# Stick-breaking attention logits: how the causal mask is applied to the far-block scores in PSUM

A Trainium2 kernel in Tile, reviewed for correctness before it was run.

## The reference

~~~python
import math
import jax, jax.numpy as jnp
from jax import lax
import numpy as np
D_MODEL = 1024
BATCH = 1
SEQ = 256
DEPTH = 4
CHUNK = 64
N_MIXERS = 3
N_RET = (DEPTH + 2) // 3
N_CONV = (DEPTH + 1) // 3
N_SB = DEPTH // 3
RET_HEADS = 4
RET_DK = D_MODEL // RET_HEADS
RET_DV = 2 * D_MODEL // RET_HEADS
ROPE_BASE = 10000.0
CONV_WIDTH = 31
SB_HEADS = 16
SB_DH = D_MODEL // SB_HEADS
SB_BLOCK = 128
D_FF = 4 * D_MODEL
EPS = 1e-6
kernel_name = "hybrid_ret_conv_stickbreak_trunk"
def rms_norm(x, w):
    xf = x.astype(jnp.float32)
    y = xf * lax.rsqrt(jnp.mean(xf * xf, axis=-1, keepdims=True) + EPS)
    return (y * w.astype(jnp.float32)).astype(x.dtype)
def layer_norm(x, w, b):
    xf = x.astype(jnp.float32)
    mu = jnp.mean(xf, axis=-1, keepdims=True)
    var = jnp.mean(jnp.square(xf - mu), axis=-1, keepdims=True)
    y = (xf - mu) * lax.rsqrt(var + EPS)
    return y * w.astype(jnp.float32) + b.astype(jnp.float32)
def apply_rotary(t, seq_len):
    half = t.shape[-1] // 2
    inv_freq = ROPE_BASE ** (-jnp.arange(half, dtype=jnp.float32) / half)
    ang = jnp.arange(seq_len, dtype=jnp.float32)[:, None] * inv_freq[None, :]
    cos = jnp.cos(ang)[:, None, :]
    sin = jnp.sin(ang)[:, None, :]
    t1, t2 = t[..., :half], t[..., half:]
    return jnp.concatenate([t1 * cos - t2 * sin, t1 * sin + t2 * cos], axis=-1)
def retention_chunkwise(q, k, v):
    b, s, h, _ = q.shape
    n = s // CHUNK
    def to_chunks(t):
        return t.reshape(b, n, CHUNK, h, -1).transpose(1, 0, 3, 2, 4)
    log_g = jnp.log(1.0 - jnp.exp2(-5.0 - jnp.arange(h, dtype=jnp.float32)))
    idx = jnp.arange(CHUNK, dtype=jnp.float32)
    intra_decay = jnp.exp(log_g[:, None, None] * jnp.abs(idx[:, None] - idx[None, :]))
    q_decay = jnp.exp(log_g[:, None] * (idx + 1.0))[..., None]
    k_decay = jnp.exp(log_g[:, None] * (CHUNK - 1.0 - idx))[..., None]
    chunk_decay = jnp.exp(log_g * CHUNK)[:, None, None]
    def step(state, inp):
        qc, kc, vc = inp
        scores = jnp.einsum('bhcd,bhsd->bhcs', qc, kc) * intra_decay
        out = (jnp.einsum('bhcs,bhse->bhce', scores, vc)
               + jnp.einsum('bhcd,bhde->bhce', qc * q_decay, state))
        state = state * chunk_decay + jnp.einsum('bhsd,bhse->bhde', kc * k_decay, vc)
        return state, out
    state0 = jnp.zeros((b, h, q.shape[-1], v.shape[-1]), jnp.float32)
    _, out = lax.scan(step, state0, (to_chunks(q), to_chunks(k), to_chunks(v)))
    return out.transpose(1, 0, 3, 2, 4).reshape(b, s, h, -1)
def retention_mixer(xn, w_in, q_gain, k_gain, gn_w, gn_b, w_out):
    b, s, _ = xn.shape
    proj = xn @ w_in
    q, k, v, g = jnp.split(proj, [D_MODEL, 2 * D_MODEL, 4 * D_MODEL], axis=-1)
    q = rms_norm(q.reshape(b, s, RET_HEADS, RET_DK), q_gain).astype(jnp.float32)
    k = rms_norm(k.reshape(b, s, RET_HEADS, RET_DK), k_gain).astype(jnp.float32)
    v = v.reshape(b, s, RET_HEADS, RET_DV).astype(jnp.float32)
    q = apply_rotary(q, s)
    k = apply_rotary(k, s) * (RET_DK ** -0.5)
    y = retention_chunkwise(q, k, v)
    mu = jnp.mean(y, axis=-1, keepdims=True)
    var = jnp.mean(jnp.square(y - mu), axis=-1, keepdims=True)
    y = (y - mu) * lax.rsqrt(var + EPS)
    y = y * gn_w.astype(jnp.float32).reshape(RET_HEADS, RET_DV) + gn_b.astype(jnp.float32).reshape(RET_HEADS, RET_DV)
    y = y.reshape(b, s, 2 * D_MODEL).astype(xn.dtype)
    return (jax.nn.silu(g) * y) @ w_out
def conformer_conv_mixer(xn, pw1_w, pw1_b, dw_w, dw_b, ln_w, ln_b, pw2_w, pw2_b):
    h = xn @ pw1_w + pw1_b
    a, gate = jnp.split(h, 2, axis=-1)
    h = a * jax.nn.sigmoid(gate)
    h = lax.conv_general_dilated(
        h, dw_w[:, None, :].astype(h.dtype), window_strides=(1,),
        padding=[(CONV_WIDTH - 1, 0)],
        dimension_numbers=('NWC', 'WIO', 'NWC'),
        feature_group_count=D_MODEL) + dw_b
    h = layer_norm(h, ln_w, ln_b)
    h = jax.nn.silu(h).astype(xn.dtype)
    return h @ pw2_w + pw2_b
def stick_breaking_mixer(xn, w_in, q_gain, k_gain, w_out):
    b, s, _ = xn.shape
    proj = xn @ w_in
    q, k, v = jnp.split(proj, 3, axis=-1)
    q = rms_norm(q.reshape(b, s, SB_HEADS, SB_DH), q_gain).astype(jnp.float32).transpose(0, 2, 1, 3)
    k = rms_norm(k.reshape(b, s, SB_HEADS, SB_DH), k_gain).astype(jnp.float32).transpose(0, 2, 1, 3)
    v = v.reshape(b, s, SB_HEADS, SB_DH).astype(jnp.float32).transpose(0, 2, 1, 3)
    scale = SB_DH ** -0.5
    outs = []
    for b0 in range(0, s, SB_BLOCK):
        kend = b0 + SB_BLOCK
        z = jnp.einsum('bhqd,bhkd->bhqk', q[:, :, b0:kend], k[:, :, :kend]) * scale
        t_idx = b0 + jnp.arange(SB_BLOCK)
        s_idx = jnp.arange(kend)
        mask = s_idx[None, :] < t_idx[:, None]
        log_1mb = jnp.where(mask, jax.nn.log_sigmoid(-z), 0.0)
        log_w = jax.nn.log_sigmoid(z) + lax.cumsum(log_1mb, axis=3, reverse=True) - log_1mb
        a = jnp.where(mask, jnp.exp(log_w), 0.0)
        outs.append(jnp.einsum('bhqk,bhkd->bhqd', a, v[:, :, :kend]))
    y = jnp.concatenate(outs, axis=2).transpose(0, 2, 1, 3).reshape(b, s, D_MODEL).astype(xn.dtype)
    return y @ w_out
def squared_relu_mlp(xn, w1, w2):
    h = jax.nn.relu(xn @ w1)
    return (h * h) @ w2
def setup_inputs(seed: int = 0) -> dict:
    key = jax.random.key(seed)
    ks = iter(jax.random.split(key, 32))
    f32 = jnp.float32
    def nrm(shape, scale):
        return jax.random.normal(next(ks), shape, f32) * scale
    def gain(shape):
        return 1.0 + 0.02 * jax.random.normal(next(ks), shape, f32)
    D = D_MODEL
    return {
        "x": jax.random.normal(next(ks), (BATCH, SEQ, D), f32),
        "norm_mix": gain((DEPTH, D)),
        "norm_ffn": gain((DEPTH, D)),
        "ret_w_in": nrm((N_RET, D, 6 * D), D ** -0.5),
        "ret_q_norm": gain((N_RET, RET_DK)),
        "ret_k_norm": gain((N_RET, RET_DK)),
        "ret_gn_w": gain((N_RET, 2 * D)),
        "ret_gn_b": nrm((N_RET, 2 * D), 0.01),
        "ret_w_out": nrm((N_RET, 2 * D, D), (2 * D) ** -0.5),
        "conv_pw1_w": nrm((N_CONV, D, 2 * D), D ** -0.5),
        "conv_pw1_b": nrm((N_CONV, 2 * D), 0.01),
        "conv_dw_w": nrm((N_CONV, CONV_WIDTH, D), CONV_WIDTH ** -0.5),
        "conv_dw_b": nrm((N_CONV, D), 0.01),
        "conv_ln_w": gain((N_CONV, D)),
        "conv_ln_b": nrm((N_CONV, D), 0.01),
        "conv_pw2_w": nrm((N_CONV, D, D), D ** -0.5),
        "conv_pw2_b": nrm((N_CONV, D), 0.01),
        "sb_w_in": nrm((N_SB, D, 3 * D), D ** -0.5),
        "sb_q_norm": gain((N_SB, SB_DH)),
        "sb_k_norm": gain((N_SB, SB_DH)),
        "sb_w_out": nrm((N_SB, D, D), D ** -0.5),
        "ffn_w1": nrm((DEPTH, D, D_FF), D ** -0.5),
        "ffn_w2": nrm((DEPTH, D_FF, D), D_FF ** -0.5),
        "final_norm": gain((D,)),
    }
def reference(x, norm_mix, norm_ffn,
              ret_w_in, ret_q_norm, ret_k_norm, ret_gn_w, ret_gn_b, ret_w_out,
              conv_pw1_w, conv_pw1_b, conv_dw_w, conv_dw_b, conv_ln_w, conv_ln_b, conv_pw2_w, conv_pw2_b,
              sb_w_in, sb_q_norm, sb_k_norm, sb_w_out,
              ffn_w1, ffn_w2, final_norm):
    for i in range(DEPTH):
        kind = i % N_MIXERS
        j = i // N_MIXERS
        h = rms_norm(x, norm_mix[i])
        if kind == 0:
            m = retention_mixer(h, ret_w_in[j], ret_q_norm[j], ret_k_norm[j],
                                ret_gn_w[j], ret_gn_b[j], ret_w_out[j])
        elif kind == 1:
            m = conformer_conv_mixer(h, conv_pw1_w[j], conv_pw1_b[j], conv_dw_w[j], conv_dw_b[j],
                                     conv_ln_w[j], conv_ln_b[j], conv_pw2_w[j], conv_pw2_b[j])
        else:
            m = stick_breaking_mixer(h, sb_w_in[j], sb_q_norm[j], sb_k_norm[j], sb_w_out[j])
        x = x + m
        x = x + squared_relu_mlp(rms_norm(x, norm_ffn[i]), ffn_w1[i], ffn_w2[i])
    return rms_norm(x, final_norm)
_drawn_inputs = setup_inputs
def setup_inputs(seed=0):
    import zlib
    import numpy as np
    out = dict(_drawn_inputs(seed))
    spreads = {}
    factors = {'ret_q_norm': 3.941,
     'ret_k_norm': 3.81,
     'ret_gn_w': 3.886,
     'ret_gn_b': 7.832,
     'conv_pw1_b': 8.0,
     'conv_dw_b': 5.859,
     'conv_ln_w': 5.426,
     'conv_ln_b': 8.0,
     'conv_pw2_b': 7.444,
     'sb_q_norm': 28.374,
     'sb_k_norm': 27.884,
     'final_norm': 8.431}
    for name, (base, spread) in spreads.items():
        noise = np.random.default_rng([zlib.crc32(name.encode()), seed]).standard_normal(out[name].shape)
        drawn = base * np.exp(spread * noise) if base else spread * noise
        out[name] = __import__('jax').numpy.asarray(drawn.astype(out[name].dtype))
    for name, factor in factors.items():
        out[name] = (out[name] * factor).astype(out[name].dtype)
    return out
~~~

## The kernel before

This version passed the check below.

Parts that the change does not touch are left out, as marked.

~~~python
import numpy as np
from contextlib import ExitStack
import concourse.bass as bass
import concourse.tile as tile
from concourse import mybir
from concourse._compat import with_exitstack
F32 = mybir.dt.float32
F32R = mybir.dt.float32r
I32 = mybir.dt.int32
AF = mybir.ActivationFunctionType
ALU = mybir.AluOpType
AX = mybir.AxisListType
P = 128
D = 1024
S = 256
DFF = 4096
DEPTH = 4
NM = 3
RH = 4
DK = 256
DV = 512
CH = 64
CW = 31
SH = 16
DH = 64
EPS = 1e-6
DST = 6
SB_ORDER = (
# ... lines 29 to 33 left out
PET = (2, 3, 4, 5, 6, 7)
DVT = (0, 1, 7)
NG = 8
HW = S + NG - 1
HL = S + CW
RAWW = 8 * HW
MANUAL = {mybir.EngineType.DVE, mybir.EngineType.PE, mybir.EngineType.Pool, mybir.EngineType.Activation}
NEG = -1e30
# ... lines 42 to 83 left out
PLAN = _plan()
NUNIT = len(PLAN)
UPC = 2
NCHUNK = NUNIT // UPC
# ... lines 88 to 124 left out
PCOL, NPCOL = _param_cols()
# ... lines 126 to 159 left out
def _const_cols():
    off, cols = 0, {}
    for key, n in [
        ("id", P), ("neg", P), ("U", P), ("m1", P), ("sc", 4), ("o32", 32), ("id32", 32), ("sel", 4),
        ("cos", S), ("sin", S), ("D", RH * 384),
    ]:
# ... lines 166 to 168 left out
CCOL, NCCOL = _const_cols()
def _consts():
# ... lines 171 to 174 left out
    put("id", np.eye(P))
    put("neg", np.where(r[:, None] >= r[None, :], NEG, 0.0))
    put("U", np.where(r[:, None] >= r[None, :], -1.0, 0.0))
    put("m1", np.full((P, P), -1.0))
    put("o32", np.full((P, 32), 1 / DK))
    put("id32", np.tile(np.eye(32), (4, 1)))
    put("sel", (r[:, None] // 32 == np.arange(4)[None, :]) / 32)
    put("sc", np.tile(np.array([[1 / 1024, 1 / 512, 1 / 256, 1 / 128]]), (P, 1)))
# ... lines 183 to 195 left out
    return out
def v3(ap, a, b):
    return ap.rearrange("p (a b) -> p a b", a=a, b=b)
class Trunk:
    def __init__(self, ctx, tc, xT, w, prm, cst, out):
        self.tc, self.nc = tc, tc.nc
        self.w_d, self.out_d, self.x_d = w, out, xT
        pool = lambda name, bufs, **k: ctx.enter_context(tc.tile_pool(name=name, bufs=bufs, **k))
# ... lines 204 to 219 left out
        self.prm0 = self.cp.tile([P, NP0], F32, name="prm0", tag="prm0")
        self.prm = self.cp.tile([P, NPCOL - NP0], F32, name="prm", tag="prm")
        self.cst = self.cp.tile([P, NCCOL], F32, name="cst", tag="cst")
        self.rawt = self.raw.tile([P, RAWW], F32, name="raw0", tag="raw")
        self.raw1 = self.raw.tile([P, RAWW], F32, name="raw1", tag="raw")
        self.ones = self.cp.tile([P, 512], mybir.dt.bfloat16, name="ones", tag="ones")
# ... lines 226 to 228 left out
        for p in range(4):
            t = self.cp.tile([P, 512], F32, name=f"x{p}", tag=f"x{p}")
# ... lines 231 to 257 left out
    def acc(self):
        return self.acc_p.tile([P, 512], F32, name=self.nm("acc"), tag="acc")
    def mis(self):
        return self.mis_p.tile([P, 512], F32, name=self.nm("mis"), tag="mis")
    def bigt(self, dt=F32):
        return self.big.tile([P, 512], dt, name=self.nm("big"), tag="big")
    def tmp(self, n=512, dt=F32):
        return self.t2.tile([P, 512], dt, name=self.nm("t2"), tag="t2")[:, :n]
    def col(self, n, tag):
        return self.colp.tile([P, n], F32, name=self.nm(tag), tag=tag)
    def unit(self, key):
# ... lines 269 to 271 left out
        if o == 0 and self.un:
            self.rawt = self.raw1
            if self.un > UPC:
                self.rawt = self.raw.tile([P, RAWW], F32, name=self.nm("raw"), tag="raw")
# ... lines 276 to 284 left out
        hi = self.wp.tile([P, 1024], F32R, name=self.nm("wh"), tag="wh")
        lo = self.wp.tile([P, 1024], F32R, name=self.nm("wl"), tag="wl")
# ... lines 287 to 326 left out
    def bcast(self, cols, tag, bufs=2):
        nc = self.nc
        ps = self.mis()
        for t in range(2):
            nc.tensor.matmul(
                ps[:, t * P : (t + 1) * P], cols[:, t : t + 1].to_broadcast([P, P]), self.id, start=True, stop=True
            )
        b = self.bc.tile([P, S], F32, name=self.nm(tag), tag=tag, bufs=bufs)
        nc.scalar.copy(b, ps[:, :S])
        return b
    def bcast_1(self, c, out):
        nc = self.nc
        ps = self.mis()
        nc.tensor.matmul(ps[:, :P], c.to_broadcast([P, P]), self.id, start=True, stop=True)
        nc.scalar.copy(out, ps[:, :P])
    def b2(self, b):
        return b.unsqueeze(1).to_broadcast([P, 2, S])
    def norm_begin(self):
        self.z = [None] * 8
        self.sq = None
    def norm_pair(self, p, wkey, wo, sq=True):
        nc = self.nc
        x = self.x[p]
        if wkey is not None:
            for j in range(2):
                s = slice(j * S, (j + 1) * S)
                wc = self.p(wkey, wo + 2 * p + j)
                z = self.zp.tile([P, 512], F32R, name=self.nm("z"), tag=f"z{2 * p + j}")
# ... lines 355 to 388 left out
    def mm_b(self, ps, w, acts, k0, first, last, before=None):
        nc = self.nc
        wh, wl = v3(w[0], 4, 256), v3(w[1], 4, 256)
        for kk in range(4):
            if before is not None:
# ... lines 394 to 405 left out
    def mm_n(self, ps, w, acts, k0, first, last, ms):
        nc = self.nc
        wh, wl = v3(w[0], 4, 256), v3(w[1], 4, 256)
        kw = dict(skip_group_check=True)
        for kk in range(4):
# ... lines 411 to 417 left out
    def mm_w(self, ps, w, acts, k0, first, last):
        nc = self.nc
        wh, wl = v3(w[0], 4, 256), v3(w[1], 4, 256)
        kw = dict(skip_group_check=True)
        for kk in range(4):
# ... lines 423 to 448 left out
    def pairs_qk(self, name, l, c0):
# ... lines 450 to 452 left out
        for kb in range(4):
            w = self.unit((name, l, "qk", kb, c0))
            wh, wl = v3(w[0], 2, 512), v3(w[1], 2, 512)
            for kk, e in ((0, 0), (0, 1), (1, 0), (1, 1)) if kb < 3 else ((0, 0), (1, 0), (0, 1), (1, 1)):
                k = kb * 2 + kk
# ... lines 458 to 475 left out
    def ffn(self, i, nxt):
# ... lines 477 to 480 left out
        for p in range(16):
# ... lines 482 to 487 left out
            if last:
                nc.vector.scalar_tensor_tensor(
                    out=v3(t, 2, S), in0=v3(ps, 2, S), scalar=0.0, in1=self.b2(rb), op0=ALU.max, op1=ALU.mult
                )
            else:
# ... lines 493 to 502 left out
        for p in range(4):
# ... lines 504 to 510 left out
            else:
                t = self.tmp()
                nc.vector.tensor_mul(v3(t, 2, S), v3(ps, 2, S), self.b2(rb))
                nc.vector.tensor_add(self.x[p], self.x[p], t)
                self.norm_pair(p, *nxt)
# ... lines 516 to 597 left out
    def retention(self, j, nxt):
# ... lines 599 to 604 left out
        for h in range(RH):
            for isk in range(2):
# ... lines 607 to 630 left out
                mc, ms = self.tmp(), self.tmp()
                nc.vector.tensor_mul(v3(mc, 2, S), v3(g, 2, S), cosb)
                nc.vector.tensor_mul(v3(ms, 2, S), v3(g, 2, S), sinb)
                o = self.bigt()
                nc.vector.tensor_sub(o[:, :S], mc[:, :S], ms[:, S:])
# ... lines 636 to 705 left out
        for h in range(RH):
# ... lines 707 to 728 left out
            m = self.col(2, "vm2")
            fh = v3(fq, 2, 4)[:, :, h]
            nc.vector.tensor_mul(m, vr[:, :2], v3(fq2, 2, 4)[:, :, h])
            nc.vector.tensor_scalar(out=m, in0=m, scalar1=EPS, scalar2=None, op0=ALU.add)
            rs = self.rsqrt(m, 2, "v")
            G = self.col(2, "G")
            nc.vector.tensor_mul(G, rs, fh)
            sg = []
            for p in range(2):
                ps = self.pair_b("ret_w_in", j, 4 * D + h * DV + p * 256, self.zs)
                t = self.tmp()
                nc.vector.tensor_mul(v3(t, 2, S), v3(ps, 2, S), self.b2(rb))
                s = self.bigt()
                nc.scalar.activation(out=s, in_=t, func=AF.Silu)
# ... lines 743 to 745 left out
            for e in range(2):
                u = self.tmp()
                nc.vector.tensor_mul(v3(u, 2, S), v3(yb[e], 2, S), self.b2(Gb))
                a = self.tmp()
                for f in range(2):
# ... lines 751 to 778 left out
    def mm_a(self, ps, w, kb):
        nc = self.nc
        wh, wl = v3(w[0], 2, 512), v3(w[1], 2, 512)
        for kk in range(2):
            k = kb * 2 + kk
# ... lines 784 to 790 left out
    def conv(self, j, nxt):
# ... lines 792 to 796 left out
        for i, d in enumerate(PET):
            strip[d] = []
            for b in range(NG // 4):
                o = self.bigt()
                nc.gpsimd.tensor_mul(
                    v3(o, 16, 32), self.c("id32", 32).unsqueeze(1).to_broadcast([P, 16, 32]),
                    self.p("dwp", (i * NG + b * 4) * 4, 16).unsqueeze(2).to_broadcast([P, 16, 32]),
                )
                strip[d].append(o)
        def spread(d):
            rows = self.dram.tile([2, 4, 32, HL], F32, name=self.nm("hd"), tag="hd")
            for i in range(2):
                nc.sync.dma_start(rows[i].rearrange("j c u -> (j c) u"), hc[d + i][:, :HL])
            t = self.raw.tile([P, RAWW], F32, name=self.nm("raw"), tag="raw")
            for s in range(4):
                last = nc.sync.dma_start(
                    v3(t[32 * s : 32 * s + 32], 8, HW),
                    rows.rearrange("i j c u -> c (i j) u")[:, :, NG * s : NG * s + HW],
                )
# ... lines 816 to 818 left out
        def gate_in(p, pg):
            u, sg = self.tmp(), self.tmp()
            nc.vector.tensor_mul(v3(u, 2, S), v3(pg, 2, S), self.b2(rb))
            for f in range(2):
                s = slice(f * S, (f + 1) * S)
                nc.scalar.activation(out=sg[:, s], in_=u[:, s], func=AF.Sigmoid, bias=self.p("pw1b", 8 + 2 * p + f))
            return sg
        def glu(p, pa, sg):
            va = self.tmp()
            nc.vector.tensor_mul(v3(va, 2, S), v3(pa, 2, S), self.b2(rb))
            for f in range(2):
                s = slice(f * S, (f + 1) * S)
# ... lines 831 to 878 left out
        def tap_pool(t, w, a, first=False, bias=False, h=None):
            pr = a if first else self.prp.tile([P, S], F32, name=self.nm("pr"), tag="pr")[:, : a.shape[1]]
# ... lines 881 to 893 left out
        L = {}
        lnb, lnr = (self.bc.tile([P, S], F32, name=self.nm(k), tag=k, bufs=1) for k in ("lnb", "lnr"))
# ... lines 896 to 898 left out
        def stats(h, *ds):
            if ("st", h) not in L:
                L["st", h] = self.mis()
            for d in ds:
                o = 32 * (d % 4)
                nc.tensor.matmul(
                    L["st", h][o : o + 32, :S], self.c("o32", 32), v3(cc[d], 2, S)[:, :, hs(h)],
                    start=d < 4, stop=d >= 4 or h == 1 and d == 2, **kw,
                )
# ... lines 908 to 952 left out
        def fin_7():
            c = cc[7][:, hs(1)]
            nc.vector.tensor_sub(c, r7[0], L["s"][:, hs(1)])
            nc.vector.tensor_add(c, c, r7[1])
            square(7, 1)
        def fin_pe(h, *ds):
            for d in ds:
                nc.vector.scalar_tensor_tensor(
                    out=cc[d][:, hs(h)], in0=pb[d][:, hs(h)], scalar=db(d), in1=L["s"][:, hs(h)],
                    op0=ALU.add, op1=ALU.subtract,
                )
                square(d, h)
        def swish_mean(t, *ds):
            for d in ds:
                c = cc[d][:, t]
                nc.vector.tensor_sub(c, c, lnb[:, t])
        def swish(t, *ds, fn=None):
            for d in ds:
                c = cc[d][:, t]
                nc.vector.tensor_mul(c, c, lnr[:, t])
                ak = dict(in_=c, func=AF.Silu, scale=self.p("lnw", d), bias=self.p("lnb", d))
                if fn is not None:
                    nc.scalar.activation(out=fn(d), **ak)
                nc.scalar.activation(out=c, **ak)
        y = {}
        def swish_hl(*ds):
            def hi(d):
                y[d] = self.bigt(F32R)
                return y[d][:, :S]
            a = slice(0, S)
            swish(a, ds[0], fn=hi)
            for d, e in zip(ds, ds[1:] + (None,)):
                if e is not None:
                    swish(a, e, fn=hi)
                nc.vector.tensor_sub(y[d][:, S:], cc[d][:, a], y[d][:, a])
        def mm_h(p, kks, h):
            for kk in kks:
                w = v3(W[p][kk // 2], 2, 256)
                for m in range(2):
                    nc.tensor.matmul(
                        ps[p][:, m * S : (m + 1) * S][:, hs(h)], w[:, kk % 2, m * P : (m + 1) * P], cc[kk][:, hs(h)],
                        start=kk == m == h == 0, stop=False, **kw,
                    )
        key = lambda kb, p: ("conv_pw2_w", j, "b", kb, p * 256)
        with self.tc.manual_schedule(engines=MANUAL):
            for w in range(CW):
                tap_pool(1, w, r1[w % 2], w < 2, w == 0)
                tap_dve(0, w, r0[w % 2], w < 2, w == 0)
            sum_1()
            taps_pe(2, 0)
            shift_a()
            shift_b()
            taps_pe(3, 0)
            taps_7(range(6))
            taps_pe(4, 0)
            shift_bb()
            shift_c()
            with self.tc.issue_after(sp.ins):
                W = [self.unit_raw(key(0, p), [(self.tmp if p < 2 else self.bigt)() for _ in range(2)]) for p in range(4)]
            fin_pe(0, 2, 3)
            fin(0, *r0)
            square(0)
            fin_pe(0, 4)
            square(1)
            taps_7(range(6, 12))
            taps_pe(5, 0)
            fin_pe(0, 5)
            taps_7(range(12, 18))
            taps_pe(2, 1)
            fin_pe(1, 2)
            stats(0, 0, 1, 2, 3)
            taps_7(range(18, 24))
            taps_pe(3, 1)
            fin_pe(1, 3)
            taps_pe(6, 0)
            taps_7(range(24, CW))
            fin_pe(0, 6)
            taps_pe(7, 0)
            fin_7()
            fin_pe(0, 7)
            taps_pe(4, 1, range(4))
            stats(0, 4, 5, 6, 7)
            stats_out(0)
            taps_pe(4, 1, range(4, NG))
            taps_pe(5, 1, range(2))
            cols_st(0, True)
            mean_in(0)
            taps_pe(5, 1, range(2, 4))
            mean_out(0)
            scale_in(0)
            swish_mean(hs(0), 0, 1, 2, 3)
            fin_pe(1, 4)
            taps_pe(5, 1, range(4, NG))
            stats(1, 0, 1, 2, 3)
            scale_out(0)
            fin_pe(1, 5)
            taps_pe(6, 1, range(4))
            swish(hs(0), 0, 1, 2, 3)
            stats(1, 4, 5, 7)
            stats_out(1)
            taps_pe(6, 1, range(4, NG))
            fin_pe(1, 6)
            ps = [self.acc() for _ in range(4)]
            mm_h(0, range(2), 0)
            cols_st(1, False)
            mm_h(0, range(2, 3), 0)
            cols_tile(1, 6, True)
            mean_in(1)
            mm_h(0, range(3, 4), 0)
            mm_h(1, range(2), 0)
            mean_out(1)
            scale_in(1)
            swish_mean(hs(1), 0, 1, 2, 3)
            mm_h(1, range(2, 4), 0)
            mm_h(2, range(2), 0)
            scale_out(1)
            mm_h(2, range(2, 4), 0)
            mm_h(3, range(4), 0)
            swish(hs(1), 0, 1, 2, 3)
            W1 = [self.unit(key(1, 0))]
            for p in range(4):
                mm_h(p, range(4), 1)
            swish_mean(slice(0, S), 4, 5, 6, 7)
            swish_hl(4, 5, 6, 7)
        evac = self.out_begin(nxt, "pw2b")
        for p in range(4):
            self.mm_b(ps[p], W1.pop(0) if W1 else self.unit(key(1, p)), lambda k: y[k], 4, False, True)
            evac(p, ps[p])
    def stick(self, j, nxt):
        nc = self.nc
        self.table("natural_log_exp_and_others")
        kw = dict(skip_group_check=True)
        Ur, m1r, idr, negr = (self.cp.tile([P, P], F32R, name=f"{k}r", tag=f"{k}r") for k in ("U", "m1", "id", "neg"))
        for t, key in ((Ur, "U"), (m1r, "m1"), (idr, "id"), (negr, "neg")):
            nc.vector.tensor_copy(t, self.c(key, P))
        G = {}
        def proj(b, kb):
            if kb == 0:
                G["p", b] = self.acc(), self.acc()
            w = self.unit(("sb_w_in", j, "qk", kb, b * 256))
            self.mm_a(G["p", b], w, kb)
        def rnorm():
            self.norm_r(False)
            G["r64"], G["rr"] = self.col(2, "r64"), self.col(4, "rr")
            nc.vector.tensor_scalar(out=G["r64"], in0=self.r2, scalar1=1.0 / DH, scalar2=None, op0=ALU.mult)
            rr = v3(G["rr"], 2, 2)
            nc.vector.tensor_scalar(out=rr[:, :, 0], in0=self.r, scalar1=DH ** -0.5, scalar2=None, op0=ALU.mult)
            nc.vector.tensor_copy(rr[:, :, 1], self.r)
        def norm(b):
            pss = G["p", b]
            m = self.col(16, "qkm")
            for t in range(2):
                sq = self.tmp()
                nc.scalar.activation(out=sq, in_=pss[t], func=AF.Square)
                ss = self.col(8, f"sbs{t}")
                nc.vector.tensor_reduce(out=ss, in_=v3(sq, 8, DH), op=ALU.add, axis=AX.X)
                nc.vector.tensor_scalar(
                    out=m[:, t * 8 : t * 8 + 8], in0=ss, scalar1=G["r64"][:, t : t + 1], scalar2=EPS,
                    op0=ALU.mult, op1=ALU.add,
                )
            rs = self.rsqrt(m, 16, "qk")
            f = self.col(16, "sbf")
            nc.vector.tensor_mul(v3(f, 4, 4), v3(rs, 4, 4), G["rr"].unsqueeze(2).to_broadcast([P, 4, 4]))
            for t in range(2):
                sc = self.tmp()
                nc.vector.tensor_mul(
                    v3(sc, 8, DH), v3(pss[t], 8, DH), f[:, t * 8 : t * 8 + 8].unsqueeze(2).to_broadcast([P, 8, DH])
                )
                G["sc", b, t] = sc
        def trans(b, isk=1):
            pt = self.mis()
            for pr in range(2):
                for t in range(2):
                    nc.tensor.transpose(
                        pt[:, pr * S + t * P : pr * S + (t + 1) * P],
                        G["sc", b, t][:, isk * S + pr * P : isk * S + (pr + 1) * P], self.id,
                    )
            G["qk"[isk], b] = self.bigt()
            nc.scalar.activation(out=G["qk"[isk], b], in_=pt, func=AF.Copy, scale=self.p(("sq", "sk")[isk]))
        def logits(b):
            z2, z0, z1 = self.mis(), self.mis(), self.mis()
            zb = G["z", b] = [z0, z1, z2]
            kT, qT = G["k", b], G["q", b]
            def near(pr, e):
                r = slice(e * DH, (e + 1) * DH)
                nc.tensor.matmul(
                    zb[e][:, pr * S : (pr + 1) * S], kT[r, pr * S : pr * S + P], qT[r, pr * S : (pr + 1) * S],
                    start=pr == 0, stop=False, **kw,
                )
            def far(pr, e):
                r = slice(e * DH, (e + 1) * DH)
                o = (2 * e + pr) * P
                nc.tensor.matmul(
                    zb[2][:, o : o + P], kT[r, pr * S + P : (pr + 1) * S], qT[r, pr * S + P : (pr + 1) * S],
                    start=pr == 0 and e == 0, stop=False, **kw,
                )
            def mask(z):
                n = z.shape[1]
                nc.tensor.matmul(z, idr, negr.unsqueeze(1).to_broadcast([P, n, P]), start=False, stop=True, **kw)
            far(0, 0), near(0, 1), far(1, 0)
            z = v3(zb[2][:, :S], 2, P)
            nc.vector.tensor_add(z, z, self.c("neg", P).unsqueeze(1).to_broadcast([P, 2, P]))
            near(0, 0), near(1, 1)
            far(0, 1), near(1, 0), far(1, 1)
            mask(v3(zb[2][:, S:], 2, P))
            for e in range(2):
                mask(v3(zb[e], 2, S)[:, :, :P])
        def soft(b):
            zb = G["z", b]
            for i in (2, 0, 1):
                ab, ex, ln, l = self.tmp(), self.tmp(), self.tmp(), self.tmp()
                nc.scalar.activation(out=ab, in_=zb[i], func=AF.Abs)
                nc.scalar.activation(out=ex, in_=ab, func=AF.Exp, scale=-1.0)
                nc.scalar.activation(out=ln, in_=ex, func=AF.Ln, bias=1.0)
                nc.vector.scalar_tensor_tensor(out=l, in0=zb[i], scalar=0.0, in1=ln, op0=ALU.max, op1=ALU.add)
                lh, ll = self.bigt(F32R), self.bigt(F32R)
                nc.vector.tensor_copy(lh, l)
                nc.vector.tensor_sub(ll, l, lh)
                G["l", b, i] = lh, ll
        def weights(b, i):
            zb = G["z", b]
            for x in G["l", b, i]:
                nc.tensor.matmul(zb[i], Ur, x, start=False, stop=True, **kw)
            if i < 2:
                o = v3(zb[i], 2, S)[:, :, P:]
                for x in G["l", b, 2]:
                    nc.tensor.matmul(o, m1r, v3(x[:, i * S : (i + 1) * S], 2, P), start=False, stop=True, **kw)
            G["A", b, i] = self.bigt()
            nc.scalar.activation(out=G["A", b, i], in_=zb[i], func=AF.Exp)
        def values(cb, kb):
            if kb == 0:
                G["pv", cb] = self.acc(), self.acc()
            pv = G["pv", cb]
            w = self.unit(("sb_w_in", j, "a", kb, 2 * D + cb * 512))
            self.mm_a(pv, w, kb)
            if kb == 3:
                for t in range(2):
                    G["v", cb, t] = self.bigt()
                    nc.scalar.activation(out=G["v", cb, t], in_=pv[t], func=AF.Copy, scale=self.r[:, t : t + 1])
        def mix(b):
            A = [G["A", b, i] for i in range(3)]
            yb = self.mis()
            for h in range(4):
                pr, e = divmod(h, 2)
                hd = b * 4 + h
                vs = slice((hd % 8) * DH, (hd % 8 + 1) * DH)
                o = yb[e * DH : (e + 1) * DH, pr * S : (pr + 1) * S]
                nc.tensor.matmul(
                    o, G["v", hd // 8, 0][:, vs], A[e][:, pr * S : (pr + 1) * S], start=True, stop=False, **kw
                )
                nc.tensor.matmul(
                    o[:, P:], G["v", hd // 8, 1][:, vs], A[2][:, (2 * e + pr) * P : (2 * e + pr + 1) * P], start=False, stop=True, **kw
                )
            G["y"] += [self.split(yb[:, :S]), self.split(yb[:, S:])]
        G["y"] = []
        table = {
            "p": proj, "r": rnorm, "n": norm, "u": lambda b: trans(b, 0), "t": trans, "l": logits, "s": soft, "w": weights, "v": values, "m": mix
        }
        def go(steps):
            for step in steps.split():
                table[step[0]](*(int(c) for c in step[1:]))
        def between(kb):
            if kb == 1:
                go(SB_ORDER[1])
        with self.tc.manual_schedule(engines={mybir.EngineType.PE}):
            go(SB_ORDER[0])
            self.out_proj("sb_w_out", j, G["y"], 2, 4, nxt, before=between)
    def run(self):
        self.epsc = self.cp.tile([P, 1], F32, name="epsc", tag="epsc")
        self.table("silu_and_others")
        self.quick = False
        self.norm_begin()
        for p in range(4):
            self.norm_pair(p, "norm_mix", 0, False)
        for i in range(DEPTH):
            kind, j = i % NM, i // NM
            self.quick = False
            (self.retention, self.conv, self.stick)[kind](j, ("norm_ffn", i * 8))
            self.quick = (i + 1) % NM == 1
            self.ffn(i, ("norm_mix", (i + 1) * 8) if i + 1 < DEPTH else None)
        self.final()
@with_exitstack
def trunk_kernel(ctx: ExitStack, tc: tile.TileContext, *args):
    Trunk(ctx, tc, *args).run()
def kernel(**inputs):
    import concourse.bacc as _bacc
    from concourse.bass_utils import run_bass_kernel_spmd as _run
    inp = {k: np.asarray(a) for k, a in inputs.items()}
    xT = np.ascontiguousarray(inp["x"][0].T.reshape(8, P, S).transpose(1, 0, 2).reshape(P, 8 * S))
    arrays = {
        "in_x": xT,
        "in_w": _pack_weights(inp),
        "in_prm": _pack_params(inp),
        "in_cst": _consts(),
    }
    nc = _bacc.Bacc("TRN2", target_bir_lowering=False, num_devices=1)
    args = [
        nc.dram_tensor(n, a.shape, mybir.dt.from_np(a.dtype), kind="ExternalInput").ap() for n, a in arrays.items()
    ]
    args.append(nc.dram_tensor("out_0", (S, D), F32, kind="ExternalOutput").ap())
    with tile.TileContext(nc, schedule_with_timeline_sim=True) as tc:
        trunk_kernel(tc, *args)
    r = _run(nc, [arrays], core_ids=[0])
    o = r.results[0]["out_0"]
    return o.reshape(1, S, D)
~~~

## The change

The causal mask on the first two diagonal score blocks of the far bank `zb[2]` is now applied on the TensorEngine, by the same identity-times-`negr` accumulating matmul that masks all the other diagonal blocks. This removes a read-modify-write of PSUM by the VectorEngine from the middle of the logits sequence. The TensorEngine no longer waits on another engine between the `far` and `near` matmuls.

~~~diff
--- before.py
+++ after.py
@@ -1149,10 +1149,9 @@
             def mask(z):
                 n = z.shape[1]
                 nc.tensor.matmul(z, idr, negr.unsqueeze(1).to_broadcast([P, n, P]), start=False, stop=True, **kw)
             far(0, 0), near(0, 1), far(1, 0)
-            z = v3(zb[2][:, :S], 2, P)
-            nc.vector.tensor_add(z, z, self.c("neg", P).unsqueeze(1).to_broadcast([P, 2, P]))
+            mask(v3(zb[2][:, :S], 2, P))
             near(0, 0), near(1, 1)
             far(0, 1), near(1, 0), far(1, 1)
             mask(v3(zb[2][:, S:], 2, P))
             for e in range(2):
~~~

## The check

The check is the build for the chip, then a run in the instruction-level simulator with its race detector on. The run must end, and the outputs must be finite and agree with the reference within bounds. The ways it can end:

A. it passes
B. a data race: two accesses to the same memory (SBUF, PSUM or DRAM) that nothing orders, a PSUM bank conflict among them
C. a semaphore race: a wait that different increments can meet, or an increment or clear that is not ordered with a wait and can change what the wait sees
D. deadlock or hang: instructions wait on each other for ever, whether the build finds the cycle, the simulator stops, or the run times out
E. NaN or inf turns up in an output or on the way
F. wrong values: finite, but they differ from the reference by more than the check allows
G. a read of memory that was never written or still holds another tile's data, or an access out of bounds
H. the build refuses the kernel: no space, an operand or instruction that the hardware rules do not allow, or a check of the builder such as low-precision accumulation
I. the chip stops the program with an error

## The review, before the run

The edit touches one PSUM bank, `zb[2]`, and one helper, `mask`. The removed instruction was a VectorEngine `tensor_add` over columns 0–255. The new one is a matmul with `idr` stationary and `negr` moving over the same columns.

**Written bits of `zb[2]`.** `far(0, 0)` has `start=pr == 0 and e == 0`, so it clears the bank and writes columns 0–127. `far(1, 0)` writes columns 128–255 with `start=False` onto clear bits, so it overwrites. The new mask covers `zb[2][:, :S]`, columns 0–255, all set by then, so it accumulates. `far(0, 1)` and `far(1, 1)` land on columns 256–383 and 384–511, still clear, and overwrite. No later `start=True` hits this bank before `weights`. No column is accumulated on before it is written.

**`stop=True` in mid-bank.** The new mask ends with `stop=True` before `far(0, 1)` continues in other columns. The flag has no effect on the bits. The unchanged code already accumulates after it: `weights` adds to every bank after the masks, and each of its matmuls carries `stop=True`. `skip_group_check=True` is passed through `**kw`.

**Row tiles in one bank.** This place deserves the least trust. `far(*, 0)` contracts over partitions 0–63 and `far(*, 1)` over 64–127, both into `zb[2]`. The Trainium skill's PSUM page says different row tiles must not write one bank at the same time. The old add also put a cross-engine dependency between the two pairs, and that is gone.

What separates them now is `mask`, which contracts over all 128 partitions. It shares rows with `far(1, 0)` before it and with `far(0, 1)` after it. PE order is fixed by `manual_schedule(engines={mybir.EngineType.PE})`, and the skill's TensorE page has matmuls start and end in program order. `near(1, 1)`, on rows 64–127 into `zb[1]`, also precedes `far(0, 1)` on the same rows. The two `far` pairs therefore cannot overlap.

A full-array mask right after a half-array matmul into the same bank is already present: `far(1, 1)` followed by `mask(v3(zb[2][:, S:], 2, P))`. The reverse order, full then half in the same bank, is new, but two `near` matmuls stand between.

**Other engines on the bank.** `soft` reads `zb[2]` on ScalarE and VectorE after all masks, and its dependency on the PE writes is tracked. Removing the add leaves one fewer PE/DVE pair on the bank.

**Operands and shapes.** The output view is `[P, 2, P]`, so `n = 2` and the moving operand is `negr` broadcast to `[P, 2, P]`, 256 columns. This is the form already used for `[:, S:]`. `idr` and `negr` are written at the top of `stick` by `tensor_copy` and stay live.

**Layout.** The output is `idr.T @ negr`, which is `neg[key, query]` and `NEG` where key ≥ query. The old add used the same constant unrotated. Scores have keys on partitions (`kT` stationary) and queries on columns, so the orientation matches.

**Numerics.** Each masked cell gets one product of 1 and -1e30 plus zeros, and unmasked cells get exact zeros. There is no 0·inf, because the constant is finite. Rounding -1e30 to F32R is harmless. `soft` gives exp(-1e30)=0, ln(1)=0 and max(z,0)=0, so `l` is 0. `weights` then keeps a huge negative value and Exp gives 0, as in the near blocks.

**Slots and deadlock.** First writes remain `zb[2]`, `zb[1]`, `zb[0]` from the `mis` tag, in the same code order. No tile is added or lengthened. Removing a PE-to-DVE-to-PE dependency cannot create a cycle, and any feasible code order stays feasible. `SB_ORDER` is not shown, but it does not change.

**Build rules.** The dtypes, the F32R operands and the output size (256 fp32 in one bank) repeat an instruction the build already accepts.

Chances: A 0.85, B 0.06, C 0.01, D 0.02, E 0.01, F 0.02, G 0.01, H 0.01, I 0.01.

Forecast: A

## The result

The version failed with a data race.

~~~text
PsumBankConflict: PSUM bank conflict (core 0): PE WRITE(mis_1322_7845) and the earlier PE WRITE(mis_1322_7845) both use PSUM bank 4, partitions 0-31, and nothing orders them: the earlier instruction is PE instruction #4680 and engine PE is only synchronized with PE instructions through #4665. PSUM collision: two Tensor Engine matmuls from different row tiles (stationary operands at SBUF partitions 0 and 64, tiling mode 64x128) write the same PSUM bank quadrant (partitions 0-127 and 0-127) without ordering. The PE array runs different row tiles of one tiling mode concurrently; on trn2 this is NRT error 1004 (PSUM_COLLISION) at 4 or more fp32 columns per matmul and silently wrong sums at 1-2 columns. Order the two with a semaphore wait, or put them on different banks. (neuron-cc's scheduler fences such pairs, in a pass concourse does not run; Tile serializes the accesses to each PSUM bank.)
Prior Instruction I-7850 :  PE Matmult out=[dt.float32@mis_1322_7845_set+128:[[512, 128], [1, 128]]] in=[dt.float32@big_1304_7789_set+384:[[512, 64], [1, 128]], dt.float32@big_1306_7796_set+384:[[512, 64], [1, 128]]] start_tensor_calc=False stop_tensor_calc=False tile_size=(64, 128) tile_position=(0, 0) 
Current Instruction I-7854 :  PE Matmult out=[dt.float32@mis_1322_7845_set+256:[[512, 128], [1, 128]]] in=[dt.float32@big_1304_7789_set+32896:[[512, 64], [1, 128]], dt.float32@big_1306_7796_set+32896:[[512, 64], [1, 128]]] start_tensor_calc=False stop_tensor_calc=False tile_size=(64, 128) tile_position=(64, 0) 
~~~

## The repair

A later version passed the same check. Against the failing version:

~~~diff
--- before.py
+++ after.py
@@ -1123,43 +1123,49 @@
             pt = self.mis()
             for pr in range(2):
                 for t in range(2):
                     nc.tensor.transpose(
                         pt[:, pr * S + t * P : pr * S + (t + 1) * P],
                         G["sc", b, t][:, isk * S + pr * P : isk * S + (pr + 1) * P], self.id,
                     )
             G["qk"[isk], b] = self.bigt()
             nc.scalar.activation(out=G["qk"[isk], b], in_=pt, func=AF.Copy, scale=self.p(("sq", "sk")[isk]))
+            if not isk:
+                G["f", b] = f = self.bigt()
+                nc.gpsimd.memset(f, 0.0)
+                for e in range(2):
+                    r = slice(e * DH, (e + 1) * DH)
+                    nc.scalar.activation(
+                        out=v3(f[r, e * S : (e + 1) * S], 2, P), in_=v3(pt, 2, S)[r, :, P:], func=AF.Copy,
+                        scale=self.p("sq")[r],
+                    )
         def logits(b):
             z2, z0, z1 = self.mis(), self.mis(), self.mis()
             zb = G["z", b] = [z0, z1, z2]
             kT, qT = G["k", b], G["q", b]
-            def near(pr, e):
-                r = slice(e * DH, (e + 1) * DH)
-                nc.tensor.matmul(
-                    zb[e][:, pr * S : (pr + 1) * S], kT[r, pr * S : pr * S + P], qT[r, pr * S : (pr + 1) * S],
-                    start=pr == 0, stop=False, **kw,
-                )
-            def far(pr, e):
-                r = slice(e * DH, (e + 1) * DH)
-                o = (2 * e + pr) * P
-                nc.tensor.matmul(
-                    zb[2][:, o : o + P], kT[r, pr * S + P : (pr + 1) * S], qT[r, pr * S + P : (pr + 1) * S],
-                    start=pr == 0 and e == 0, stop=False, **kw,
-                )
+            for e in range(2):
+                for pr in range(2):
+                    o = (2 * e + pr) * P
+                    nc.tensor.matmul(
+                        zb[2][:, o : o + P], kT[:, pr * S + P : (pr + 1) * S], G["f", b][:, o : o + P],
+                        start=o == 0, stop=False, **kw,
+                    )
             def mask(z):
                 n = z.shape[1]
                 nc.tensor.matmul(z, idr, negr.unsqueeze(1).to_broadcast([P, n, P]), start=False, stop=True, **kw)
-            far(0, 0), near(0, 1), far(1, 0)
-            mask(v3(zb[2][:, :S], 2, P))
-            near(0, 0), near(1, 1)
-            far(0, 1), near(1, 0), far(1, 1)
-            mask(v3(zb[2][:, S:], 2, P))
+            mask(v3(zb[2], 4, P))
+            for pr in range(2):
+                for e in range(2):
+                    r = slice(e * DH, (e + 1) * DH)
+                    nc.tensor.matmul(
+                        zb[e][:, pr * S : (pr + 1) * S], kT[r, pr * S : pr * S + P], qT[r, pr * S : (pr + 1) * S],
+                        start=pr == 0, stop=False, **kw,
+                    )
             for e in range(2):
                 mask(v3(zb[e], 2, S)[:, :, :P])
         def soft(b):
             zb = G["z", b]
             for i in (2, 0, 1):
                 ab, ex, ln, l = self.tmp(), self.tmp(), self.tmp(), self.tmp()
                 nc.scalar.activation(out=ab, in_=zb[i], func=AF.Abs)
                 nc.scalar.activation(out=ex, in_=ab, func=AF.Exp, scale=-1.0)
                 nc.scalar.activation(out=ln, in_=ex, func=AF.Ln, bias=1.0)
~~~

## Which parts matter

Each of these was run through the same check:

- only the part of the repair at lines 1132 to 1132 (from `def logits(b):`) of the failing version: failed with a data race, as before
- only the part of the repair at lines 1152 to 1156 (from `far(0, 0), near(0, 1), far(1, 0)`) of the failing version: read memory that it had not written, or went out of bounds ("RuntimeError: Attempt to read data for psum tensor mis_1322_7845 (id: 176) accessed memory that's potentially conflicting with /   - mis_995_6002 (line 261, id: 133)")
- the repair without its part at lines 1136 to 1148 (from `def near(pr, e):`) of the failing version: read memory that it had not written, or went out of bounds ("RuntimeError: Attempt to read data for psum tensor mis_1323_7849 (id: 176) accessed memory that's potentially conflicting with /   - mis_995_6002 (line 261, id: 133)")

## Why

**The fault.** `far(pr, e)` contracts over `kT[r, ...]` with `r = slice(e * DH, (e + 1) * DH)`. `far(*, 0)` therefore uses the row tile at SBUF partition 0 and `far(*, 1)` the one at partition 64. Both write `zb[2]`, one PSUM bank.

The tool's operands name the pair.
- The prior instruction has output offset `+128` and `tile_position=(0, 0)`. With `o = (2 * e + pr) * P`, that is `far(1, 0)`.
- The current one has output `+256` and input offset 32896 = 64 × 512 + 128, with `tile_position=(64, 0)`. That is `far(0, 1)`.
- The names I-7850 and I-7854 are four apart. That fits the code order after `far(1, 0)`: `mask`, `near(0, 0)`, `near(1, 1)`, `far(0, 1)`.

In the passing version the two stood on either side of `nc.vector.tensor_add(z, z, ...)`, which reads and writes `zb[2]`. The VectorEngine had to wait for `far(1, 0)`. The next PE write to that bank, `far(0, 1)`, had to wait for the VectorEngine. That round trip ordered the two row tiles by semaphore.

The change replaced the add with `mask(v3(zb[2][:, :S], 2, P))`, another PE instruction. Nothing between the two `far` pairs now makes PE wait for its own earlier write. The message says so: `far(1, 0)` is #4680, and PE is "only synchronized with PE instructions through #4665". Program order, with a full-array matmul in between, does not count as ordering for this check.

The masking itself was not what the tool objected to. `zb[0]` and `zb[1]` are written by `near` from one row tile each, plus full-array matmuls, so the same PE mask causes no conflict there.

**The repair.** The curing lines are the new far matmuls, which use `kT[:, pr * S + P : (pr + 1) * S]` with `G["f", b][:, o : o + P]`. They contract over all 128 partitions, so no two row tiles meet in `zb[2]` any more. The sums stay right because `f` is zeroed by `nc.gpsimd.memset(f, 0.0)` and filled only on the 64 partitions of head `e` in that head's columns. The other head's rows of `kT` are multiplied by zero. This removes the hazard and does not merely hide it.

**What the part runs decide.**
- The block inserted before line 1132, which builds `f`, fails alone with the same race, because nothing reads `f` yet. It is needed as the operand of the new matmuls.
- Lines 1152 to 1156 alone drop every call to `far`. The first instruction left that touches `zb[2]` is then `mask` with `start=False`, which starts no new group and can add to what an earlier `mis` tile left in the bank, and a read of those bytes is refused.
- The repair without lines 1136 to 1148 fails the same way for the same reason. By reading, that replacement carries the cure; no run isolates it, since without it no far matmul is issued at all.

Merging the two masks into `mask(v3(zb[2], 4, P))` and moving `near` after them appear to be rearrangement only. No run isolates them.

The smallest known repair is to put the `tensor_add` back, since that version passed. A semaphore wait between the pairs, or separate banks for the two heads, are the message's own suggestions.

**Not settled.** The runs do not show which instruction #4665 is, or whether other `far` pairs would also have been reported.

## On a chip

Possibly: the Trainium skill's PSUM page reports that two TensorE writes from different row tiles of one tiling mode into one bank and quadrant raise error 1004 at four or more fp32 columns, and these matmuls write 128 columns each. Here a full-array matmul and two `near` matmuls stand between the pair, and nothing shown measures whether they would keep the two writes apart in time, so harm on a chip is possible but not established.

## The review in hindsight

The review found the exact place, called it the one that "deserves the least trust", and noted that the old add's cross-engine dependency "is gone". It then closed the suspicion with "The two `far` pairs therefore cannot overlap" and gave B only 0.06.

That step went wrong. It assumed that a full-array matmul between two row tiles, together with in-order start and end of matmuls, counts as ordering. The pages state the in-order start and end, but none says that this orders two row tiles on one bank. The PSUM page, which the review leaned on for the hazard, quotes the rule that software must ensure synchronization between row tiles. The check does not accept in-order issue on PE as such a synchronization.

The code offered a sign. Every other diagonal block was masked on PE, and the only VectorEngine mask stood exactly between the `e = 0` and `e = 1` writes to the one bank that both row tiles use. Asking which wait carries PE past `far(1, 0)` once the add is gone finds none in the printed lines. The review's checks of written bits, orientation and shapes were not contradicted by the run.

## What to carry to other kernels

When an instruction on another engine is removed from between two PE writes to one PSUM bank, check whether its semaphore round trip was what ordered them. List the start partition and contraction height of every matmul into that bank. If two row tiles of one tiling mode meet there, ask what keeps them apart, for example a wait or an explicit drain, separate banks, or a full-array contraction whose unused rows are zeroed. Do not count PE program order, or a full-height matmul in between, as ordering.
